# A change to a kernel

A Trainium2 kernel in Tile. Each change is traced through the code before it is run; then its result is given, and at the end why.

## The inputs

From the reference program:

~~~python
D_MODEL = 1024
BATCH = 1
SEQ = 512
DEPTH = 1
CHUNK = 64
EPS = 1e-6
D_A = D_MODEL
CONV_A = 3
D_B = D_MODEL
LRU_HEADS = 16
LRU_BW = D_B // LRU_HEADS
CONV_B = 4
LRU_C = 8.0
D_C = D_MODEL
RWKV_HEAD = 64
RWKV_HEADS = D_C // RWKV_HEAD
R_W = 64
R_A = 64
R_V = 32
R_G = 128
LNX_EPS = RWKV_HEAD * 1e-5
D_FF = 4 * D_MODEL
N_BRANCH = 3
COLS_A = 3 * D_A
COLS_B = 2 * D_B
COLS_GATE = N_BRANCH * D_MODEL
COLS_C = 3 * D_C + R_W + R_A + R_G
N_IN = COLS_A + COLS_B + COLS_GATE + COLS_C
DEPTH_2 = 2
GRID_W = 64
Q_BLOCK = 128
ROPE_THETA = 10000.0
MLA_HEADS = 8
MLA_Q_LORA = 512
MLA_KV_LORA = 256
MLA_NOPE = 64
MLA_ROPE = 32
MLA_V = 64
GQA_Q_HEADS = 8
GQA_KV_HEADS = 2
GQA_HEAD_DIM = 64
DIFF_HEADS = 8
DIFF_QK = 64
DIFF_V = 2 * DIFF_QK
REL_BUCKETS = 32
REL_MAX_DIST = 128
MOE_GROUPS = 4
MOE_EXPERTS_PER_GROUP = 8
MOE_EXPERTS = MOE_GROUPS * MOE_EXPERTS_PER_GROUP
MOE_TOP_K = 2
MOE_HIDDEN = 512
MOE_BLOCK = 128
AB_IN = sum(AB_SPLITS)
C_OUT = DIFF_HEADS * DIFF_V
def setup_inputs(seed=0):
    out = dict(first_inputs(seed))
    for name, value in second_inputs(seed + 1).items():
        if name != "x":
            out[name + "_2"] = value
    return out
def setup_inputs(seed=0):
    import zlib
    import numpy as np
    out = dict(_drawn_inputs(seed))
    spreads = {}
    factors = {'merge_b': 8.0,
     'lru_conv_b': 5.93,
     'lru_ba': 8.0,
     'lru_bi': 8.0,
     'rwkv_w2': 8.0,
     'rwkv_a0': 3.889,
     'rwkv_a2': 3.914,
     'rwkv_kk': 3.74,
     'rwkv_ka': 3.554,
     'rwkv_lnx_g': 3.142,
     'rwkv_lnx_b': 8.0,
     'norm_mix_2': 8.0,
     'norm_ffn_2': 4.076,
     'ab_q_a_norm_2': 8.0,
     'ab_w_qb_2': 3.135,
     'ab_kv_a_norm_2': 8.0,
     'ab_mla_qn_2': 8.0,
     'ab_mla_kn_2': 8.0,
     'ab_gqa_qn_2': 8.0,
     'ab_gqa_kn_2': 8.0,
     'c_qn_2': 8.0,
     'c_kn_2': 8.0,
     'c_lam_q1_2': 6.641,
     'c_lam_k1_2': 3.791,
     'c_lam_q2_2': 5.016,
     'c_lam_k2_2': 200.0,
     'c_subln_2': 8.0,
     'moe_b_group_2': 5.707,
     'moe_b_expert_2': 7.805}
    for name, (base, spread) in spreads.items():
        noise = np.random.default_rng([zlib.crc32(name.encode()), seed]).standard_normal(out[name].shape)
        drawn = base * np.exp(spread * noise) if base else spread * noise
        out[name] = __import__('jax').numpy.asarray(drawn.astype(out[name].dtype))
    for name, factor in factors.items():
        out[name] = (out[name] * factor).astype(out[name].dtype)
    return out
~~~

## The kernel

This version passes the check below. Parts that the changes do not touch are left out, as marked.

~~~python
import math
from contextlib import ExitStack
import numpy as np
import concourse.bass as bass
import concourse.tile as tile
from concourse import mybir
F32 = mybir.dt.float32
F32R = mybir.dt.float32r
I32 = mybir.dt.int32
AF = mybir.ActivationFunctionType
ALU = mybir.AluOpType
AX = mybir.AxisListType
PSUM = bass.MemoryType.PSUM
DRAM = bass.MemoryType.DRAM
P = 128
T = 512
D = 1024
NJ = D // P
# ... lines 19 to 78 left out
    return dict(ident=np.eye(P, dtype=np.float32))
# ... lines 80 to 89 left out
def split3(nc, hi, lo, full, eng_lo=None):
    nc.scalar.activation(hi, full, AF.Copy)
    (eng_lo or nc.vector).tensor_tensor(lo, full, hi.bitcast(F32), op=ALU.subtract)
# ... lines 93 to 96 left out
def row_squares(nc, K, ss, x, b, half, eng=None, junk=None):
# ... lines 98 to 102 left out
def inv_rms(nc, K, ss, b, n=D, eps=1e-6):
# ... lines 104 to 107 left out
    nc.gpsimd.tensor_tensor(r, v, K.mhalf, op=ALU.pow)
    return r
def sums(K, name):
    return K.small.tile([P, 4, 2], F32, tag="ss" + name, name="ss" + name)
# ... lines 112 to 126 left out
def plan(K, w, gate=None):
    K.plan += [(w[i], gate) for i in range(w.shape[0])]
def to_channels(nc, K, ps, xn, k):
    pt = ps.tile([P, T], F32, tag="mm", name="pt")
# ... lines 131 to 133 left out
def channels(nc, K, ps, xn, gain, shift=None, tmp=None):
    for k in range(NJ):
        pt = to_channels(nc, K, ps, xn, k)
# ... lines 137 to 151 left out
    K.chunks, K.n_chunks = g, 0
def first_block(tc, K, d, stage=9, dbg=None):
# ... lines 154 to 156 left out
    es2 = ExitStack()
# ... lines 158 to 168 left out
    hh, hl = K.hh, K.hl
# ... lines 170 to 178 left out
    V = lambda n, j: pv[:, VI[n] * NJ + j: VI[n] * NJ + j + 1]
# ... lines 180 to 186 left out
    ident = K.ident
# ... lines 188 to 239 left out
    K.plan, K.got = [(d["win"][i], None) for i in order], []
# ... lines 241 to 262 left out
    def side(g, wait=0):
        sides.append([g, wait])
    def shift(out, src, mu, om):
        nc.scalar.activation(out, src, AF.Copy, scale=om)
# ... lines 267 to 285 left out
    NB = 2
# ... lines 287 to 310 left out
        nc.gpsimd.tensor_tensor(r, r, K.mhalf.unsqueeze(1).to_broadcast([P, 4, 2]), op=ALU.pow)
# ... lines 312 to 319 left out
    def rkv(j, st):
# ... lines 321 to 362 left out
        def rest():
            rn = head_turn(rb)
            kk = ks
# ... lines 366 to 382 left out
            for hb in range(2):
# ... lines 384 to 386 left out
                for c8 in range(8):
# ... lines 388 to 390 left out
                    for h in range(2):
                        q = slice(64 * h, 64 * h + 64)
                        nc.tensor.matmul(pm[q, c8], bk[q, c].rearrange("p a l -> p (a l)"),
                                         ar[q, :, c], start=True, stop=True,
                                         tile_position=(64 * h, 64 * h))
# ... lines 396 to 400 left out
            for hb in range(2):
# ... lines 402 to 404 left out
                for c8 in range(8):
# ... lines 406 to 408 left out
                    for h in range(2):
                        q = slice(64 * h, 64 * h + 64)
                        nc.tensor.matmul(pb[q, c8], bk[q, c].rearrange("p a l -> p (a l)"), ident[q, q], start=True, stop=True,
                                         tile_position=(64 * h, 64 * h))
                nc.scalar.activation(BK[:, hb * 8:hb * 8 + 8], pb, AF.Copy)
            yield
            for hb in range(2):
# ... lines 416 to 418 left out
                for c8 in range(8):
# ... lines 420 to 422 left out
                    for h in range(2):
                        q = slice(64 * h, 64 * h + 64)
                        o = slice(64 * h + 32, 64 * h + 64)
                        nc.tensor.matmul(pb[o, c8], vs[q, c * L:(c + 1) * L], cen[q, q], start=True, stop=True,
                                         tile_position=(64 * h, 64 * h + 32))
# ... lines 428 to 439 left out
            for g in range(4):
                if g == 2:
                    yield
                for c4 in range(4):
                    c = 4 * g + c4
                    for h in range(2):
                        o2 = slice(64 * h + 32, 64 * h + 64)
                        nc.tensor.matmul(pb[h][32 * c4:32 * c4 + 32, g], MT[o2, c, 0:L], st["vz"][o2, c, jj], start=True, stop=True,
                                         tile_position=(64 * h + 32, 32 * c4))
# ... lines 449 to 464 left out
        at = tp.tile([2 * n, L, L], F32, tag="at", name="at", bufs=1)
# ... lines 466 to 507 left out
    def chain(st):
        Vz = st["vz"]
        u0 = None
        ys = [psx.tile([P, T], F32, tag="y", name="y") for _ in range(NB)]
        heads = [(jj, h, slice(64 * h, 64 * h + 64)) for jj in range(NB) for h in range(2)]
        for c in range(NCH):
            uv = Vz[:, c]
            if c:
                for jj, h, q in heads:
                    nc.tensor.matmul(psr[64 * h:64 * h + 32, 0, jj], st["MT"][jj][q, c, 0:L], u0[q, jj], start=True, stop=True,
                                     tile_position=(64 * h, 64 * h))
                uv = tp.tile([P, NB, 64], F32, tag="uv", name="uv")
                nc.vector.tensor_tensor(uv, psr[:, 0], Vz[:, c], op=ALU.add)
            if c < NCH - 1:
                for jj, h, q in heads:
                    nc.tensor.matmul(psr[q, 1, jj], st["BK"][jj][q, c], uv[q, jj], start=True, stop=True,
                                     tile_position=(64 * h, 64 * h))
# ... lines 525 to 536 left out
            u0 = un
        return ys
    gc, m_d = {}, set()
    def rwkv_out(j, st, y):
# ... lines 541 to 555 left out
        while j not in m_d:
            yield
        m_ = reload_m(j)
        while j not in gc:
            yield
        nc.vector.scalar_tensor_tensor(ysb, gc.pop(j), 1.0, ysb, op0=ALU.add, op1=ALU.mult)
        nc.gpsimd.tensor_tensor(m_, m_, ysb, op=ALU.add)
# ... lines 563 to 566 left out
    def reload_m(j):
        m_ = wtile("m")
# ... lines 569 to 588 left out
        for _ in range(3):
# ... lines 590 to 599 left out
    def abg(j):
# ... lines 601 to 634 left out
        m_ = wtile("m")
        nc.vector.scalar_tensor_tensor(m_, t, 1.0, ya, op0=ALU.add, op1=ALU.mult)
# ... lines 637 to 642 left out
        nc.gpsimd.tensor_tensor(m_, m_, hb, op=ALU.add)
# ... lines 644 to 651 left out
    def batch(b):
# ... lines 653 to 657 left out
        ys = chain(st)
# ... lines 659 to 675 left out
    for j, (tag, shape, bufs) in enumerate([("AM", [P, 4, P], 2)] * 2 + [("MV", [P, 2, 4, 64], 2)] * 2 + [("wc", [P, NCH, L + 1], 1), ("wi", [P, NCH, L + 1], 1)]):
# ... lines 677 to 688 left out
    K.grow = xp.tile([P, D], F32, name="grow")
    K.es_gm = ExitStack()
# ... lines 691 to 710 left out
        for _ in range(1 + n_tick[0] % 2):
# ... lines 712 to 754 left out
    def up(g):
        gh = gp.tile([P, G, T], F32R, tag="gh", name="gh")
        gl = gp.tile([P, G, T], F32R, tag="gl", name="gl")
        for q in range(G):
            wh, wl = weights(nc, K)
            tick()
            o = ps.tile([P, T], F32, tag="mm", name="o1")
            for k in range(NJ):
                need(K, k)
                c = slice(k * P, (k + 1) * P)
                mm3(nc, o, wh[:, c], wl[:, c], hh[:, k], hl[:, k], k == 0, k == NJ - 1)
            r = tp.tile([P, T], F32, tag="r", name="r")
            nc.scalar.activation(r, o, AF.Relu)
            nc.gpsimd.tensor_tensor(r, r, r, op=ALU.mult)
            split3(nc, gh[:, q], gl[:, q], r)
        return gh, gl
# ... lines 771 to 786 left out
    K.v1 = K.small.tile([P, 4], F32, tag="fv", name="v1", bufs=1)
# ... lines 788 to 798 left out
        for _ in mod_channels(nc, K, ps, xn, 0, 0, xnp):
# ... lines 800 to 818 left out
def lay_out_second(i):
# ... lines 820 to 828 left out
    mq, mk, gq, gk = (g(f"ab_{n}")[0] for n in ("mla_qn", "mla_kn", "gqa_qn", "gqa_kn"))
# ... lines 830 to 846 left out
def ada(tc, K, d, tp, ps):
# ... lines 848 to 850 left out
    th = K.small.tile([P, NJ], F32, tag="cth", name="cth")
# ... lines 852 to 856 left out
    K.norms = K.cg.tile([P, 4 * NJ], F32, name="norms")
    nc.sync.dma_start(K.norms, d["norms"])
    K.mod = []
    K.dgate = K.dram.tile([2, 2, D], F32, name="dgate")
    for l in range(2):
        mod = K.cg.tile([P, 6, NJ], F32, name=f"mod{l}")
        for q in range(6):
# ... lines 864 to 872 left out
            for h in range(2):
# ... lines 874 to 876 left out
                for k in range(4):
                    nc.tensor.transpose(o[:, k], acc[:, h * T + k * P:h * T + (k + 1) * P], K.ident)
# ... lines 879 to 882 left out
        K.mod.append(mod)
def mod_gain(nc, K, l, s):
    t = K.small.tile([P, NJ], F32, tag="mg", name="mg")
# ... lines 886 to 891 left out
    K.es_wp = ExitStack()
    K.wp = K.es_wp.enter_context(tc.tile_pool(name=f"wp{l}", bufs=2, side="right", reuse_waits="tile"))
# ... lines 894 to 919 left out
def tok_product(nc, K, psa, n, kper, nk, lhs, done=None):
    acc = [psa.tile([P, T], F32, tag="acc", name="acc")[:, :n] for _ in range(4)]
    for i in range(nk // kper):
        wh, wl = weights(nc, K)
        for b in range(4):
            t = slice(b * P, (b + 1) * P)
            for q in range(kper):
                k = i * kper + q
                ah, al = lhs(k)
                c = slice(q * n, (q + 1) * n)
# ... lines 930 to 937 left out
    nc.gpsimd.tensor_tensor(out, out, K.mhalf.to_broadcast(list(out.shape)), op=ALU.pow)
def residual(nc, K, psa, x, lhs, ss, side):
    n_ = [0]
    for half in range(2):
        c = slice(half * T, (half + 1) * T)
# ... lines 943 to 949 left out
def scores(nc, S, qT, kT, rows, t):
    kw = dict(tile_position=(rows.start, 0)) if rows.stop - rows.start <= 64 else {}
# ... lines 952 to 954 left out
def pipeline(n, stages):
    last = max(lag for lag, _ in stages)
# ... lines 957 to 960 left out
def attention_ab(tc, K, d, dbg=None):
# ... lines 962 to 974 left out
    hlhs = lambda k: (K.hh[:, k], K.hl[:, k])
# ... lines 976 to 980 left out
    for b, a in enumerate(tok_product(nc, K, psa, 512, 2, NJ, hlhs)):
        nc.scalar.activation(gq[:, b, 0:8].rearrange("p h e -> p (h e)"), a, AF.Copy)
    for b, a in enumerate(tok_product(nc, K, psa, 256, 4, NJ, hlhs)):
        nc.scalar.activation(gq[:, b, 8:12].rearrange("p (h q) e -> p h q e", q=2),
                             a[:, :128].rearrange("p (h e) -> p h e", e=64).unsqueeze(2).to_broadcast([P, 2, 2, 64]), AF.Copy)
        nc.scalar.activation(vg[:, b].rearrange("p h e -> p (h e)"), a[:, 128:], AF.Copy)
    def head_stats(t, nh, e, b, tag):
        sq = tp.tile([P, 16 * 96], F32, tag="sq", name="sq", bufs=1)[:, :nh * e]
        nc.scalar.activation(sq, t[:, b].rearrange("p h e -> p (h e)"), AF.Square)
        ss = K.small.tile([P, 16], F32, tag="nm", name="ss" + tag, bufs=4)[:, :nh]
        nc.vector.tensor_reduce(ss, sq.rearrange("p (h e) -> p h e", e=e), axis=AX.X, op=ALU.add)
        rr = K.small.tile([P, nh], F32, tag="rr" + tag, name="rr" + tag, bufs=4)
# ... lines 993 to 1017 left out
    for b, a in enumerate(tok_product(nc, K, psa, 512, 2, NJ, hlhs)):
        nc.scalar.activation(cq[:, b], a, AF.Copy)
        nc.scalar.activation(K.junk, cq[:, b], AF.Square, accum_out=st[:, 0, b:b + 1])
    for b, a in enumerate(tok_product(nc, K, psa, 288, 2, NJ, hlhs)):
        nc.scalar.activation(ckv[:, b], a, AF.Copy)
# ... lines 1023 to 1028 left out
    for k in range(6):
        src = cq[:, :, k * P:(k + 1) * P] if k < 4 else ckv[:, :, (k - 4) * P:(k - 3) * P]
        pt = ps.tile([P, T], F32, tag="mm", name="pt")
        for b in range(4):
            nc.tensor.transpose(pt[:, b * P:(b + 1) * P], src[:, b], K.ident)
        nc.scalar.activation(cth[:, k], pt, AF.Copy, scale=lng[:, k:k + 1])
        nc.vector.scalar_tensor_tensor(ctl[:, k], pt, lng[:, k:k + 1], cth[:, k].bitcast(F32), op0=ALU.mult, op1=ALU.subtract)
    r1 = K.small.tile([P, 16], F32, tag="nm", name="r1", bufs=4)[:, :4]
    nc.gpsimd.tensor_tensor(r1, K.v1, K.mhalf.to_broadcast([P, 4]), op=ALU.pow)
# ... lines 1038 to 1040 left out
    def heads_T(src, n, tag, scale, ps):
        pt = ps.tile([P, T], F32, tag="mm", name="ht")
        for b in range(4):
            nc.tensor.transpose(pt[:n, b * P:(b + 1) * P], src[:, b], K.ident)
        h = qt.tile([P, T], F32R, tag=tag + "h", name=tag + "h")
        lo = qt.tile([P, T], F32R, tag=tag + "l", name=tag + "l")
        nc.scalar.activation(h[:n], pt[:n], AF.Copy, scale=scale)
# ... lines 1048 to 1065 left out
    for i in range(2):
        for b, a in enumerate(tok_product(nc, K, psa, 384, 2, 4, clhs)):
            nc.scalar.activation(mq[:, b, 4 * i:4 * i + 4].rearrange("p h e -> p (h e)"), a, AF.Copy, scale=sr[:, 0, b:b + 1])
    for i in range(2):
        if i:
            prepare(0, ps)
        for b, a in enumerate(tok_product(nc, K, psa, 512, 2, 2, vlhs)):
            a4 = a.rearrange("p (h e) -> p h e", e=128)
            nc.scalar.activation(mq[:, b, 8 + 4 * i:12 + 4 * i, 0:64], a4[:, :, :64], AF.Copy, scale=sr[:, 1, b:b + 1])
            nc.scalar.activation(va[:, b, 4 * i:4 * i + 4], a4[:, :, 64:], AF.Copy, scale=sr[:, 1, b:b + 1])
# ... lines 1076 to 1084 left out
    def ahead(n):
# ... lines 1086 to 1097 left out
    def soft(n):
        u, b = n // 4, n % 4
        S = pss.tile([P, T], F32, tag="S", name="S")
        scores(nc, S, qTs[u], kTs[u], slice(64 * (u % 2), 64 * (u % 2) + 64) if u < 8 else slice(0, 96), slice(b * P, (b + 1) * P))
        nm = K.small.tile([P, 16], F32, tag="nm", name="nm", bufs=4)[:, 0:1]
        nc.vector.tensor_reduce(nm, S, axis=AX.X, op=ALU.max, negate=True)
        pr = prs[n] = pp.tile([P, T], F32, tag="pr", name="pr", bufs=4)
        s = K.small.tile([P, 1], F32, tag="s", name="s", bufs=4)
# ... lines 1106 to 1108 left out
    def turn(n):
# ... lines 1110 to 1112 left out
        pt = pst.tile([P, 4, P], F32, tag="mm", name="prT")
        for k in range(4):
            nc.tensor.transpose(pt[:, k], prs[n][:, k * P:(k + 1) * P], K.ident)
        if b % 2:
            nc.scalar.activation(PTs[u][:, :, b * P:(b + 1) * P], pt, AF.Copy)
        else:
            nc.vector.tensor_copy(PTs[u][:, :, b * P:(b + 1) * P], pt)
    def values(n):
# ... lines 1121 to 1124 left out
        for k in range(4):
            for i in range(2):
                v = vg[:, k, j // 2] if j < 4 else va[:, k, 2 * (j - 4) + i]
                nc.tensor.matmul(o[64 * i:64 * i + 64], v, PTs[2 * j + i][:, k], start=k == 0, stop=k == 3, tile_position=(0, 64 * i))
        j = (j + 4) % 8
        nc.scalar.activation(K.hh[:, j], o, AF.Copy)
        nc.vector.tensor_tensor(K.hl[:, j], o, K.hh[:, j].bitcast(F32), op=ALU.subtract)
    pipeline(64, [(0, ahead), (0, soft), (0, side), (3, turn), (4, values)])
    esB.close()
    es.close()
    K.es_gm.close()
    finish_mixer(tc, K, l, hlhs)
def plan_out(K, wo):
    for h in range(2):
        plan(K, wo[:, h], K.grow[:, h * T:(h + 1) * T])
def finish_mixer(tc, K, l, lhs):
    nc = tc.nc
    open_moe(tc, K, l)
    with tc.tile_pool(name=f"psao{l}", bufs=4, space=PSUM, reuse_waits="tile") as psa, \
            tc.tile_pool(name=f"pslo{l}", bufs=1, space=PSUM, reuse_waits="tile") as psl:
        K.ss = sums(K, "x")
        residual(nc, K, psa, K.x, lhs, K.ss, router(nc, K, l, psl))
    K.es_wp.close()
# ... lines 1148 to 1154 stand in the diff
    reset = np.tile((np.arange(4 * NE) % 4 != 0).astype(np.float32)[None], (P, 1))
    iota = np.tile(np.arange(256, dtype=np.float32)[None], (P, 1))
    sp = (np.arange(P, dtype=np.float32)[:, None] + 128 * np.arange(16, dtype=np.float32)[None])
    im8 = np.tile(np.arange(8, dtype=np.float32)[None] - 8, (P, 1))
    e64 = np.tile(64 * np.arange(NE, dtype=np.float32)[None], (P, 1))
    return dict(mo_t=np.ascontiguousarray(np.concatenate([tri, im8, e64, reset], 1)), mo_c=np.ascontiguousarray(np.concatenate([iota, sp], 1)))
def lay_out_moe(i):
    g = lambda n: np.asarray(i[n + "_2"])
    wr = []
    br = []
    for l in range(2):
        w = np.concatenate([g("moe_w_group")[l], g("moe_w_expert")[l].transpose(1, 0, 2).reshape(D, NE)], 1)
        w = np.concatenate([w, np.zeros((D, 28), w.dtype)], 1)
        wr.append(w.reshape(NJ, P, 64).transpose(1, 0, 2))
        br.append(np.concatenate([g("moe_b_group")[l], g("moe_b_expert")[l].reshape(NE)]))
    return dict(mo_wr=np.ascontiguousarray(np.stack(wr)), mo_br=np.ascontiguousarray(np.stack(br)),
                moe_w_up=g("moe_w_up"), moe_w_down=g("moe_w_down"))
def open_moe(tc, K, l):
    nc, d = tc.nc, K.d
    K.es_moe, K.es_ew = ExitStack(), ExitStack()
    K.cm = cm = K.es_moe.enter_context(tc.tile_pool(name=f"cm{l}", bufs=1, reuse_waits="tile"))
    K.ew = K.es_ew.enter_context(tc.tile_pool(name=f"ew{l}", bufs=K.new, reuse_waits="tile"))
# ... lines 1177 to 1180 left out
    K.moe = (load([P, 256 + 16], d["mo_c"], "mc"), load([P, NJ, 64], d["mo_wr"][l], "wr"), load([P, 36], d["mo_br"][l:l + 1].to_broadcast([P, 36]), "br"))
def router(nc, K, l, ps):
    mc, wr, br = K.moe
    V, S_ = nc.vector, nc.scalar
# ... lines 1185 to 1187 left out
    pl = [ps.tile([P, 4, 36], F32, tag="pl", name="pl", bufs=2) for _ in range(3)]
    part = K.cm.tile([P, 4, 36], F32, name="part")
    K.logits = le, lg = K.cm.tile([P, 4, NE], F32, name="le"), K.cm.tile([P, 4, 4], F32, name="lg")
    K.router = gain, shift, wr
    K.rows = K.cm.tile([P, 2, T], F32, name="rows")
# ... lines 1193 to 1198 left out
        V.tensor_tensor(br, br, o, op=ALU.add)
        V.tensor_tensor(wr, wr, gain.unsqueeze(2).to_broadcast([P, NJ, 64]), op=ALU.mult)
    def turn(half, b):
        pt = ps.tile([P, 4, P], F32, tag="x", name="pt", bufs=2)
        for k in range(4):
            nc.tensor.transpose(pt[:, k], x[:, b, half * T + k * P:half * T + k * P + P], K.ident)
        if half or b % 2:
            S_.activation(turned[b], pt, AF.Copy)
        else:
            V.tensor_copy(turned[b], pt)
    def mult(half, b):
        o = pl[half + b // 3 if half else 0][:, b]
        if half:
            nc.tensor.matmul(o, K.ident, part[:, b], start=True, stop=False)
        for k in range(4):
            nc.tensor.matmul(o, turned[b][:, k], wr[:, 4 * half + k, 0:36], start=half == 0 and k == 0, stop=k == 3)
        if half == 0 and b == 3:
            V.tensor_copy(part, pl[0])
# ... lines 1217 to 1219 left out
    def side(n):
# ... lines 1221 to 1228 left out
        if n >= 12:
            K.rr.append(inv_rms(nc, K, K.ss, n - 12))
# ... lines 1231 to 1241 left out
def moe(tc, K, d, l, dbg=None):
# ... lines 1243 to 1251 left out
    px = pool(f"px{l}", 2, space=PSUM, side="left")
    pu = pool(f"pu{l}", 1, space=PSUM, side="left")
    pd = pool(f"pd{l}", 1, space=PSUM, side="left")
    gk = pool(f"gk{l}", 2)
    t1 = pool1(f"mt{l}")
    V, G_, S_ = nc.vector, nc.gpsimd, nc.scalar
# ... lines 1258 to 1264 left out
    hlv = K.hl.rearrange("p k t -> p (k t)").rearrange("p (b f) -> p b f", f=D)
    def modulate(eng, out, src, k):
        if eng is S_:
            S_.activation(out, src, AF.Identity, scale=gain[:, k:k + 1], bias=shift[:, k:k + 1])
# ... lines 1269 to 1271 left out
    for b in range(4):
        for h in range(2):
            c = slice(h * T, (h + 1) * T)
            if b < 2:
                G_.tensor_scalar(hhv[:, b, c], x[:, b, c], rr[b], 0.0, op0=ALU.mult, op1=ALU.add)
            else:
                S_.activation(hhv[:, b, c], x[:, b, c], AF.Copy, scale=rr[b])
            if b < 2:
                V.scalar_tensor_tensor(hlv[:, b, c], x[:, b, c], rr[b], hhv[:, b, c].bitcast(F32), op0=ALU.mult, op1=ALU.subtract)
            else:
                t = t1.tile([P, T], F32, tag="tab", name="lo")
                G_.tensor_scalar(t, x[:, b, c], rr[b], 0.0, op0=ALU.mult, op1=ALU.add)
                G_.tensor_tensor(hlv[:, b, c], t, hhv[:, b, c].bitcast(F32), op=ALU.subtract)
# ... lines 1285 to 1294 left out
        V.tensor_reduce(mx, v, axis=AX.X, op=ALU.max)
        q = tl(m, n)
        V.tensor_tensor(q, v, bc(mx.unsqueeze(2), m, n), op=ALU.is_equal)
        V.tensor_tensor(q, q, bc(im8[:, :n].unsqueeze(1), m, n), op=ALU.mult)
        mn = tl(m)
        V.tensor_reduce(mn, q, axis=AX.X, op=ALU.min)
# ... lines 1301 to 1307 left out
    V.tensor_tensor(ohs, oh1, oh2, op=ALU.add)
# ... lines 1309 to 1314 left out
    pc = px.tile([P, 5, NE], F32, tag="c", name="pc")
# ... lines 1316 to 1319 left out
    for i, oh in enumerate((oh1, oh2)):
        V.tensor_tensor(A[:, i].rearrange("p b (g e) -> p b g e", e=8), v4(oh), og, op=ALU.mult)
    far, sl_ = tl(NE, 4), tl(NE, 4)
    V.tensor_scalar(far, rank, float(CAP), BIG, op0=ALU.is_ge, op1=ALU.mult)
    V.tensor_tensor(sl_, rank, bc(e64.unsqueeze(2), NE, 4), op=ALU.add)
    V.tensor_tensor(far, far, sl_, op=ALU.add)
    prod = tl(2, 4, NE)
    slot, slot2 = tl(2, 4, keep=True), tl(2, 4, keep=True)
    by = lambda t: bc(t.rearrange("p e b -> p b e").unsqueeze(1), 2, 4, NE)
    V.tensor_tensor(prod, A, by(far), op=ALU.mult)
    V.tensor_reduce(slot, prod, axis=AX.X, op=ALU.add)
    def gather(g, xe):
        Gm = gk.tile([P, 4, 256], F32R, tag="Gm", name="Gm", bufs=1)
        sg = slot
        if g:
            sg = K.small.tile([P, 2, 4], F32, tag="sg", name="sg")
            V.tensor_scalar(sg, slot2, -256.0 * g, None, op0=ALU.add)
        for b in range(4):
            V.tensor_scalar(Gm[:, b], iota, sg[:, 0, b:b + 1], None, op0=ALU.is_equal)
        for b in range(4):
            V.scalar_tensor_tensor(Gm[:, b], iota, sg[:, 1, b:b + 1], Gm[:, b].bitcast(F32), op0=ALU.is_equal, op1=ALU.add)
        yield
        for k2 in range(4):
            t = gk.tile([P, 2, 256], F32, tag=f"xe{k2}", name="xe", bufs=1)
            o = px.tile([P, 2, 256], F32, tag="x", name="xg")
            for i in range(2):
                c = slice((2 * k2 + i) * P, (2 * k2 + i + 1) * P)
                for b in range(4):
                    nc.tensor.matmul(o[:, i], hhv[:, b, c], Gm[:, b], start=b == 0, stop=False)
                    nc.tensor.matmul(o[:, i], hlv[:, b, c], Gm[:, b], start=False, stop=b == 3)
            for i in range(2):
                modulate(S_ if i else V, t[:, i], o[:, i], 2 * k2 + i)
            xe.append(t)
            yield
    def load_e(src, e, i):
        t = ew.tile([P, 2, D], F32, tag="ew", name="ew")
        rows = slice(2 * i * P, (2 * i + 2) * P)
        if isinstance(e, int):
            nc.sync.dma_start(t, src[l, e, rows].rearrange("(k p) f -> p k f", p=P))
        else:
            nc.sync.dma_start(t, src[l, bass.ds(e, 1), rows].rearrange("o (k p) f -> p (o k) f", p=P))
        return t
    def pair_experts(q):
        if 2 * q < FIXED:
            return 2 * q, 2 * q + 1
        return [nc.values_load(seat[0:1, e:e + 1], engines=(mybir.EngineType.SP,), min_val=0, max_val=NE - 1) for e in (2 * q, 2 * q + 1)]
    late = []
    def up(q, es2, xe, step=lambda i: None):
        held = []
        c0 = (q % 2) * P
        o = [pu.tile([P, T], F32, tag=f"u{h}", name=f"u{h}") for h in range(2)]
        for i in range(4):
            step(i)
            ws = [load_e(d["moe_w_up"], e, i) for e in es2]
# ... lines 1374 to 1381 stand in the diff
                        nc.tensor.matmul(o[h][s], xe[i][:, kk, c0 + 64 * z:c0 + 64 * z + 64], ws[z][:, kk, h * T:(h + 1) * T],
                                         start=k == 0, stop=k == NJ - 1, tile_position=(0, 64 * z))
        return o, held
    ge = tl(4, 4)
    V.tensor_tensor(ge, lg, bc(gmx.unsqueeze(2), 4, 4), op=ALU.subtract)
    S_.activation(ge, ge, AF.Exp)
    gs = tl(4)
    V.tensor_reduce(gs, ge, axis=AX.X, op=ALU.add)
    e2 = tl(4, 4)
    V.tensor_tensor(e2, m2.rearrange("p (b g) -> p b g", g=4), m1.rearrange("p (b g) -> p b g", g=4), op=ALU.subtract)
    V.tensor_tensor(e2, e2, ohg, op=ALU.mult)
    d2 = tl(4)
    V.tensor_reduce(d2, e2, axis=AX.X, op=ALU.add)
    S_.activation(d2, d2, AF.Exp)
    gate = tl(2, 4, keep=True)
    V.scalar_tensor_tensor(gs, d2, 1.0, gs, op0=ALU.add, op1=ALU.mult)
    V.reciprocal(gate[:, 0], gs)
    V.tensor_tensor(gate[:, 1], gate[:, 0], d2, op=ALU.mult)
    rows, grow = K.rows, gp.tile([P, 2, T], F32, name="grow")
    def turned(src, q):
        o = px.tile([P, T], F32, tag="c", name="rowt")
        for b in range(4):
            nc.tensor.matmul(o[:, b * P:(b + 1) * P], src[:, q, b:b + 1].to_broadcast([P, P]), K.ident, start=True, stop=True)
        return o
    def turn(n, src, q, dst):
        o = turned(src, q)
        if n % 2:
            S_.activation(dst, o, AF.Copy)
# ... lines 1410 to 1414 left out
    def past():
        pn = px.tile([P, NE], F32, tag="c", name="pn")
# ... lines 1417 to 1421 left out
        V.tensor_reduce(top, mine, axis=AX.X, op=ALU.max)
        V.scalar_tensor_tensor(mine, mine, top, e64, op0=ALU.is_equal, op1=ALU.mult)
        V.tensor_reduce(es, mine, axis=AX.X, op=ALU.max)
        V.tensor_scalar(mine, e64, es, None, op0=ALU.is_equal)
        V.tensor_scalar(top, es, -1.0, float(CAP * MORE), op0=ALU.mult, op1=ALU.add)
        V.tensor_scalar(seats, mine, top, None, op0=ALU.mult)
        V.tensor_tensor(seats[:, MORE:MORE + 1], seats[:, MORE:MORE + 1], top, op=ALU.subtract)
        V.tensor_tensor(prod, A, bc(seats.unsqueeze(1).unsqueeze(1), 2, 4, NE), op=ALU.mult)
        move = tl(2, 4)
        V.tensor_reduce(move, prod, axis=AX.X, op=ALU.add)
        V.tensor_tensor(slot2, slot, move, op=ALU.add)
        V.tensor_tensor(seats, seats, e64, op=ALU.add)
        V.tensor_scalar(seat, seats, 1.0 / CAP, None, op0=ALU.mult)
        nb = tl(NE)
        V.tensor_scalar(nb, cnt, float(CAP), None, op0=ALU.is_gt)
# ... lines 1437 to 1439 left out
        V.tensor_tensor(nbm, nb, mine, op=ALU.mult)
        V.tensor_reduce(own, nbm, axis=AX.X, op=ALU.max)
        V.tensor_scalar(own, own, 1.0, None, op0=ALU.max)
        V.tensor_tensor(nb, nb, nbm, op=ALU.subtract)
        inc = tl(NE)
        V.tensor_tensor_scan(inc, nb, nb, 0.0, op0=ALU.add, op1=ALU.bypass)
        V.tensor_scalar(inc, inc, own, None, op0=ALU.add)
        exc = tl(NE)
        V.tensor_tensor(exc, inc, nb, op=ALU.subtract)
        V.tensor_scalar(mine, mine, -1.0, 1.0, op0=ALU.mult, op1=ALU.add)
        V.tensor_tensor(exc, exc, mine, op=ALU.mult)
# ... lines 1451 to 1454 left out
        V.tensor_reduce(tabr, tab, axis=AX.X, op=ALU.add)
# ... lines 1456 to 1461 left out
        V.tensor_tensor(sl_, rank, bc(exc.unsqueeze(2), NE, 4), op=ALU.add)
        V.tensor_scalar(far, rank, float(CAP), BIG, op0=ALU.is_lt, op1=ALU.mult)
        V.tensor_tensor(sl_, sl_, far, op=ALU.subtract)
        V.tensor_tensor(prod, A, by(sl_), op=ALU.mult)
        V.tensor_reduce(oslot, prod, axis=AX.X, op=ALU.add)
    g2b = K.grow
    gate_rows(nc, K, g2b, l, 1)
    xe = []
    rows0 = gather(0, xe)
# ... lines 1471 to 1474 left out
            past()
            for q in range(2):
                turn(q, slot2, q, rows[:, q])
        if i == 2:
            for q in range(2):
                turn(q + 1, gate, q, grow[:, q])
    hidden = up(0, pair_experts(0), xe, step)
    es1.close()
    sp64 = K.cm.tile([P, 1], F32, name="sp64")
    V.tensor_copy(sp64[0:64], sp[0:64, 0:1])
    V.tensor_scalar(sp64[64:128], sp[64:128, 0:1], -64.0, None, op0=ALU.add)
    keep = dict(sp64=sp64, oslot=oslot, orow=rows, grow=grow, iota=iota, sp=sp, g2b=g2b, tabi=tabi, hhv=hhv, hlv=hlv, modulate=modulate)
    wk = pool(f"wk{l}", 2)
    def slots_of(rows, places, GT, tmp, gs1):
        for i in range(2):
            V.scalar_tensor_tensor(tmp, rows[i], places, grow[:, i], op0=ALU.is_equal, op1=ALU.mult, accum_out=gs1[:, i:i + 1])
# ... lines 1491 to 1507 stand in the diff
            pass
        pt = px.tile([P, 4, P], F32, tag="x", name="aT")
# ... lines 1510 to 1516 stand in the diff
            for kk in range(2):
                k = 2 * i + kk
                for h in range(2):
                    for z in range(2):
# ... lines 1521 to 1533 stand in the diff
                for z in range(2):
                    nc.tensor.matmul(u[a][64 * z:64 * z + 64], xo[:, k], held[k // 2][:, k % 2, a * T + z * 256:a * T + z * 256 + 256],
                                     start=k == 0, stop=k == NJ - 1, tile_position=(0, 64 * z))
# ... lines 1537 to 1572 stand in the diff
                y = wk.tile([P, T], F32, tag="sl", name="y", bufs=1)
# ... lines 1574 to 1590 stand in the diff
    with tc.manual_schedule(engines={mybir.EngineType.PE}):
        for q in range(NE // 2):
            ahead, then = [], xe
            if q % 2 and q < NE // 2 - 1:
# ... lines 1595 to 1610 stand in the diff
    es.close()
    K.es_ew.close()
    overflow(tc, K, d, l, keep | dict(xo=xo))
    es_g.close()
    if l == 0:
        open_wp(tc, K, 1)
    K.es_moe.close()
def gather_more(nc, K, og, iota, hhv, hlv, modulate, xo, new_gm, new_xr, new_ps):
    V, S_ = nc.vector, nc.scalar
    Gm = new_gm()
    for b in range(4):
        V.tensor_scalar(Gm[:, b], iota[:, :64], og[:, 0, b:b + 1], None, op0=ALU.is_equal)
    for b in range(4):
        V.scalar_tensor_tensor(Gm[:, b], iota[:, :64], og[:, 1, b:b + 1], Gm[:, b].bitcast(F32), op0=ALU.is_equal, op1=ALU.add)
    for h in range(2):
        o = new_ps()
        for b in range(4):
            for i, w in enumerate((hhv, hlv)):
                nc.tensor.matmul(o[:64], Gm[:, b], w[:, b, h * T:(h + 1) * T], start=b == 0 and i == 0, stop=b == 3 and i == 1)
        xr = new_xr()[:64]
        S_.activation(xr, o[:64], AF.Copy)
        o = new_ps().rearrange("p (c e) -> p c e", e=P)[:, :, :64]
        for c in range(4):
            nc.tensor.transpose(o[:, c], xr[:, c * P:(c + 1) * P], K.ident[:64, :64])
        for c in range(4):
            modulate(V if h else S_, xo[:, 4 * h + c], o[:, c], 4 * h + c)
def overflow(tc, K, d, l, k_):
    nc = tc.nc
    V, G_, S_ = nc.vector, nc.gpsimd, nc.scalar
    x = K.x
    oslot, orow, grow, iota, sp, g2b, tabi, hhv, hlv = (k_[n] for n in ("oslot", "orow", "grow", "iota", "sp", "g2b", "tabi", "hhv", "hlv"))
    xe = k_["xo"]
# ... lines 1643 to 1650 left out
    def block(it):
        with tc.tile_pool(name=f"ow{l}", bufs=6, reuse_waits="tile") as ow, \
                tc.tile_pool(name=f"ok{l}", bufs=1, reuse_waits="tile") as wk, \
                tc.tile_pool(name=f"op{l}", bufs=2, space=PSUM, reuse_waits="tile") as ps, \
                tc.tile_pool(name=f"oq{l}", bufs=1, space=PSUM, reuse_waits="tile") as pq:
# ... lines 1656 to 1661 left out
            sg = wk.tile([P, 2, 4], F32, name="sg")
            V.tensor_scalar(sg, oslot, sp64[:, 1:2], None, op0=ALU.subtract)
            gather_more(nc, K, sg, iota, hhv, hlv, modulate, xe, lambda: wk.tile([P, 4, 64], F32R, name="Gm"),
                        lambda: wk.tile([P, T], F32, tag="xr", name="xr", bufs=2), lambda: pq.tile([P, T], F32, tag="y", name="xg"))
            for q in range(2):
                o = pq.tile([P, T], F32, tag="y", name="rowt")
                for b in range(4):
                    nc.tensor.matmul(o[:, b * P:(b + 1) * P], oslot[:, q, b:b + 1].to_broadcast([P, P]), K.ident, start=True, stop=True)
                V.tensor_copy(orow[:, q], o)
            spq = wk.tile([P, 1], F32, name="spq")
            V.tensor_tensor(spq, sp64[:, 0:1], sp64[:, 1:2], op=ALU.add)
            gs = wk.tile([P, 2], F32, name="gs")
            GT = wk.tile([P, T], F32R, name="GT")
            tm = wk.tile([P, T], F32, name="tm")
            for i in range(2):
                V.scalar_tensor_tensor(tm, orow[:, i], spq, grow[:, i], op0=ALU.is_equal, op1=ALU.mult, accum_out=gs[:, i:i + 1])
            V.tensor_tensor(gs[:, 0:1], gs[:, 0:1], gs[:, 1:2], op=ALU.add)
            V.tensor_scalar(tm, orow[:, 0], spq, None, op0=ALU.is_equal)
            V.scalar_tensor_tensor(GT, orow[:, 1], spq, tm, op0=ALU.is_equal, op1=ALU.add)
            u = [pq.tile([P, T], F32, tag=f"u{a}", name=f"u{a}")[:, :256] for a in range(2)]
            for i in range(4):
                w = load_e(d["moe_w_up"], i)
                for kk in range(2):
                    k = 2 * i + kk
                    for a in range(2):
                        for z in range(2):
                            nc.tensor.matmul(u[a][64 * z:64 * z + 64], xe[:, k], w[:, kk, a * T + z * 256:a * T + z * 256 + 256],
                                             start=k == 0, stop=k == NJ - 1, tile_position=(0, 64 * z))
            sl = wk.tile([P, 256], F32, name="sl")
            S_.activation(sl, u[0], AF.Silu)
            V.scalar_tensor_tensor(sl, u[1], gs[:, 0:1], sl, op0=ALU.mult, op1=ALU.mult)
            pt = ps.tile([P, 2, P], F32, tag="x", name="aT")
            for c in range(2):
                nc.tensor.transpose(pt[:, c], sl[:, c * P:(c + 1) * P], K.ident)
            aT = wk.tile([P, 2, P], F32, name="aT")
            S_.activation(aT, pt, AF.Copy)
            y = pq.tile([P, T], F32, tag="y", name="y")
            for i in range(2):
                w = load_e(d["moe_w_down"], i)
                for kk in range(2):
                    for z in range(2):
                        nc.tensor.matmul(y[64 * z:64 * z + 64], aT[:, kk, 64 * i:64 * i + 64], w[:, kk, z * T:(z + 1) * T],
                                         start=i == 0 and kk == 0, stop=i == 1 and kk == 1, tile_position=(0, 64 * z))
            ys = wk.tile([P, T], F32, name="ys")
            yh = wk.tile([P, T], F32R, name="yh")
            yl = wk.tile([P, T], F32R, name="yl")
            for h in range(2):
                q = slice(64 * h, 64 * h + 64)
                V.tensor_tensor(ys[q], y[q], g2b[q, h * T:(h + 1) * T], op=ALU.mult)
            split3(nc, yh, yl, ys)
            for b in range(4):
                for h in range(2):
                    q = slice(64 * h, 64 * h + 64)
                    o = ps.tile([P, T], F32, tag="c", name="cb", bufs=3)
                    t = GT[q, b * P:(b + 1) * P]
                    nc.tensor.matmul(o, t, yh[q], start=True, stop=False, tile_position=(64 * h, 0))
                    nc.tensor.matmul(o, t, yl[q], start=False, stop=True, tile_position=(64 * h, 0))
                    c = slice(h * T, (h + 1) * T)
# ... lines 1720 to 1747 left out
def bias_rows(tc, K, d, wtile, ps):
    nc = tc.nc
    drf = K.dram.tile([8, NR], F32, name="drf")
    K.drb = K.dram.tile([8, P, NR], F32, name="drb")
    rb = wtile("rb_")
    nc.sync.dma_start(rb[:32, :8], d["rel_bias"])
    for h in range(2):
        c = slice(h * T, (h + 1) * T)
# ... lines 1756 to 1758 left out
        nc.tensor.matmul(o[:8], rb[:32, :8], oh[:32], start=True, stop=True, tile_position=(0, 0))
# ... lines 1760 to 1762 left out
def c_constants(nc, K, d, tp):
    V, S_ = nc.vector, nc.scalar
# ... lines 1765 to 1775 left out
    S_.activation(ls, ls, AF.Exp)
    nlam = K.cg.tile([P, 1], F32, name="nlam")
    V.scalar_tensor_tensor(nlam, ls[:, 1:2], -LAMBDA_INIT, ls[:, 0:1], op0=ALU.add, op1=ALU.subtract)
    K.cc = gains, sub, nlam
def mixer_c(tc, K, d, dbg=None):
    nc = tc.nc
    V, G_, S_ = nc.vector, nc.gpsimd, nc.scalar
# ... lines 1783 to 1796 left out
    hlhs = lambda k: (K.hh[:, k], K.hl[:, k])
    with tc.tile_pool(name="cxn", bufs=1, reuse_waits="tile") as xp:
# ... lines 1799 to 1804 left out
        for _ in mod_channels(nc, K, ps, xn, l, 0, xp):
            pass
# ... lines 1807 to 1811 left out
    def heads_T(src, tag, g, ps):
        pt = ps.tile([P, T], F32, tag="mm", name="ht")
        for b in range(4):
            nc.tensor.transpose(pt[:, b * P:(b + 1) * P], src[:, b], K.ident)
        h = qt.tile([P, T], F32R, tag=tag + "h", name=tag + "h")
        lo = qt.tile([P, T], F32R, tag=tag + "l", name=tag + "l")
        S_.activation(h, pt, AF.Copy, scale=g)
        V.scalar_tensor_tensor(lo, pt, g, h.bitcast(F32), op0=ALU.mult, op1=ALU.subtract)
        return h, lo
    st = {}
    def prepare(h, ps):
        gi = h // 4
        e = slice(h % 4 * 128, h % 4 * 128 + 128)
# ... lines 1825 to 1832 left out
        c.rs = K.small.tile([P, 4, 2], F32, tag="rs", name="rs", bufs=3)
        c.A = {}
    for gi in range(2):
        for wi, nm in ((0 + gi, "q"), (2 + gi, "k"), (4 + gi, "v")):
# ... lines 1837 to 1839 left out
            for b, a in enumerate(tok_product(nc, K, psa, T, 2, NJ, hlhs)):
                if b % 2 or nm != "v":
                    S_.activation(t[:, b], a, AF.Copy)
# ... lines 1843 to 1847 left out
                S_.activation(sq, t[:, b], AF.Square)
                ss = K.small.tile([P, 8], F32, tag="css", name="css")
                V.tensor_reduce(ss, sq.rearrange("p (h e) -> p h e", e=64), axis=AX.X, op=ALU.add)
                rr = K.small.tile([P, 8], F32, tag="crr", name="crr", bufs=10)
                pow_rows(nc, K, ss, 64, 1e-6, rr)
                later.append((t[:, b].rearrange("p (h e) -> p h e", e=64), rr))
            while len(later) > (0 if nm == "v" else 4):
                tv, rr = later.pop(0)
                G_.tensor_tensor(tv, tv, rr.unsqueeze(2).to_broadcast([P, 8, 64]), op=ALU.mult)
# ... lines 1857 to 1864 left out
    def ahead(n):
        if n % 4 == 2 and n // 4 < 7:
            prepare(n // 4 + 1, pst)
    def soft(n):
        c, b = st[n // 4], n % 4
        t = slice(b * P, (b + 1) * P)
        pr = []
        sm = K.small.tile([P, 2], F32, tag="sm", name="sm", bufs=4)
        for s in range(2):
            S = pss.tile([P, T], F32, tag="S", name="S")
            scores(nc, S, c.qT, c.kT, slice(64 * s, 64 * s + 64), t)
            p = pp.tile([P, T], F32, tag=f"p{s}", name=f"p{s}", bufs=3)
            mx = K.small.tile([P, 1], F32, tag="mx", name="mx", bufs=6)
            V.tensor_tensor_reduce(p, S, c.Tb[:, 384 - P * b:896 - P * b], 1.0, -3.0e38, ALU.add, ALU.max, mx)
            G_.tensor_scalar(mx, mx, -1.0, 0.0, op0=ALU.mult, op1=ALU.add)
            S_.activation(p, p, AF.Exp, bias=mx, accum_out=sm[:, s:s + 1])
            pr.append(p)
        V.reciprocal(c.rs[:, b], sm)
        rho = K.small.tile([P, 1], F32, tag="rho", name="rho", bufs=4)
        V.scalar_tensor_tensor(rho, c.rs[:, b, 1:2], sm[:, 0:1], nlam, op0=ALU.mult, op1=ALU.mult)
        c.A[b] = pp.tile([P, T], F32, tag="A", name="A", bufs=3)
        V.scalar_tensor_tensor(c.A[b], pr[1], rho, pr[0], op0=ALU.mult, op1=ALU.add)
    def turn(n):
# ... lines 1888 to 1891 left out
        for k in range(4):
            nc.tensor.transpose(pt[:, k], c.A[b][:, k * P:(k + 1) * P], K.ident)
        S_.activation(c.PT[:, :, b * P:(b + 1) * P], pt, AF.Copy)
    def values(n):
# ... lines 1896 to 1902 left out
        ss = K.small.tile([P, 4], F32, tag="oss", name="oss")
        sq = tp.tile([P, T], F32, tag="sq", name="osq")
        c.on = tp.tile([P, 4, P], F32, tag="on", name="on")
        S_.activation(c.on, o, AF.Copy)
        for b in range(4):
            S_.activation(sq[:, b * P:(b + 1) * P], c.on[:, b], AF.Square, scale=c.rs[:, b, 0:1], accum_out=ss[:, b:b + 1])
        rr = K.small.tile([P, 4], F32, tag="orr", name="orr")
        pow_rows(nc, K, ss, 128, 1e-6, rr)
        V.tensor_tensor(rr, rr, c.rs[:, :, 0], op=ALU.mult)
        G_.tensor_tensor(c.on, c.on, rr.unsqueeze(2).to_broadcast([P, 4, P]), op=ALU.mult)
    def finish(n):
# ... lines 1914 to 1917 left out
        for b in range(4):
            nc.tensor.transpose(pt[:, b * P:(b + 1) * P], st[h].on[:, b], K.ident)
# ... lines 1920 to 1932 left out
def program(tc, d, out):
    nc = tc.nc
    with ExitStack() as es:
# ... lines 1936 to 1942 left out
        K.ident = cg.tile([P, P], F32, name="ident")
# ... lines 1944 to 1949 left out
        K.hl = hp.tile([P, NJ, T], F32R, name="hl")
# ... lines 1951 to 1972 left out
~~~

## The check

Each version is built for the chip and then run in the instruction-level simulator with its race detector on. The run must end, and the outputs must be finite and agree with the reference within bounds. A version can fail by a data race, a semaphore race, a deadlock, NaN or inf, wrong values, a read of memory that it has not written, or a refusal by the build. The simulator fills memory that was never written with NaN and refuses most reads of bytes that still belong to an earlier tile. Tile gives a tile its slot at its first write; tiles of one tag take their slots in the order in which the code first writes them, while other ready work may be reordered; a deadlock over slots is found when the kernel is built.

## Change 1, to the kernel above

~~~diff
--- before.py
+++ after.py
@@ -1148,7 +1148,7 @@
 NE = 32
 CAP = 64
 FIXED = 4
-MORE = 31
+MORE = 29
 BIG = 1.0e6
 def moe_constants():
     tri = (np.arange(P)[:, None] < np.arange(P)[None, :]).astype(np.float32) - 1
@@ -1374,8 +1374,9 @@
             held.append(ws[1])
             for kk in range(2):
                 k = 2 * i + kk
-                if 1 < k < 7 and late:
-                    late.pop(0)()
+                if 1 < k < 7:
+                    for _ in range(-(-(len(late) - 3) // (7 - k))):
+                        late.pop(0)()
                 for h in range(2):
                     for z in range(2):
                         s = slice(64 * z, 64 * z + 64)
@@ -1491,17 +1492,18 @@
         V.tensor_tensor(gs1[:, 0:1], gs1[:, 0:1], gs1[:, 1:2], op=ALU.add)
         V.tensor_scalar(tmp, rows[0], places, None, op0=ALU.is_equal)
         V.scalar_tensor_tensor(GT, rows[1], places, tmp, op0=ALU.is_equal, op1=ALU.add)
-    def pair(q, xe, between, more=None):
+    def pair(q, xe, between):
+        here = q == MORE // 2
         es2 = pair_experts(q)
         gs1 = K.small.tile([P, 2], F32, tag="gs1", name="gs1")
         GT = wk.tile([P, T], F32R, tag="GT", name="GT")
         aT = wk.tile([P, 4, P], F32, tag="aT", name="aT", bufs=1)
         tmp = wk.tile([P, T], F32, tag="sl", name="tmp", bufs=1)
         slots_of((rows[:, 0], rows[:, 1]), sp[:, q:q + 1], GT, tmp, gs1)
-        o, held = up(q, es2, xe) if q else hidden
+        u, held = up(q, es2, xe) if q else hidden
         sl = wk.tile([P, T], F32, tag="sl", name="sl", bufs=1)
-        S_.activation(sl, o[0], AF.Silu)
-        V.scalar_tensor_tensor(sl, o[1], gs1[:, 0:1], sl, op0=ALU.mult, op1=ALU.mult)
+        S_.activation(sl, u[0], AF.Silu)
+        V.scalar_tensor_tensor(sl, u[1], gs1[:, 0:1], sl, op0=ALU.mult, op1=ALU.mult)
         while late:
             late.pop(0)()
         for _ in between:
@@ -1510,7 +1512,7 @@
         for k in range(4):
             nc.tensor.transpose(pt[:, k], sl[:, k * P:(k + 1) * P], K.ident)
         S_.activation(aT, pt, AF.Copy)
-        down = more(held) if more else None
+        extra = more_up(held, m_[1]) if here else None
         o = [pd.tile([P, T], F32, tag=f"d{h}", name=f"d{h}") for h in range(2)]
         for i in range(2):
             ws = [load_e(d["moe_w_down"], e, i) for e in es2]
@@ -1521,13 +1523,16 @@
                         s = slice(64 * z, 64 * z + 64)
                         nc.tensor.matmul(o[h][s], aT[:, k, s], ws[z][:, kk, h * T:(h + 1) * T],
                                          start=k == 0, stop=k == 3, tile_position=(0, 64 * z))
-            if down:
-                down(i, ws[1])
-        return GT, o
-    def more(held):
-        gs = K.small.tile([P, 2], F32, tag="gs1", name="gso")
-        GT = m_["GT"] = gk.tile([P, T], F32R, tag="xe0", name="GTo", bufs=1)
+            held.append(ws[1])
+        if here:
+            combine_more(m_[0], more_down(extra, held[4:]))
+        combine(GT, o)
+    def more_slots():
+        gs = K.small.tile([P, 2], F32, tag="gso", name="gso", bufs=1)
+        GT = gk.tile([P, T], F32R, tag="Gm", name="GTo", bufs=1)
         slots_of([turned(oslot, q) for q in range(2)], sp64, GT, wk.tile([P, T], F32, tag="sl", name="tmo", bufs=1), gs)
+        return GT, gs
+    def more_up(held, gs):
         u = [pu.tile([P, T], F32, tag=f"u{a}", name=f"uo{a}")[:, :256] for a in range(2)]
         for k in range(NJ):
             for a in range(2):
@@ -1537,36 +1542,39 @@
         sl = wk.tile([P, T], F32, tag="sl", name="slo", bufs=1)[:, :256]
         S_.activation(sl, u[0], AF.Silu)
         V.scalar_tensor_tensor(sl, u[1], gs[:, 0:1], sl, op0=ALU.mult, op1=ALU.mult)
-        aT = gk.tile([P, 2, P], F32, tag="xe1", name="aTo", bufs=1)
-        ws = []
-        def down(i, w):
-            ws.append(w)
-            if i == 0:
-                pt = px.tile([P, 4, P], F32, tag="x", name="aTo")[:, :2]
-                for c in range(2):
-                    nc.tensor.transpose(pt[:, c], sl[:, c * P:(c + 1) * P], K.ident)
-                S_.activation(aT, pt, AF.Copy)
-                m_["y"] = pu.tile([P, T], F32, tag="u0", name="yo")
-                return
-            y = m_["y"]
-            for i, w in enumerate(ws):
-                for kk in range(2):
-                    for z in range(2):
-                        nc.tensor.matmul(y[64 * z:64 * z + 64], aT[:, kk, 64 * i:64 * i + 64], w[:, kk, z * T:(z + 1) * T],
-                                         start=i == 0 and kk == 0, stop=i == 1 and kk == 1, tile_position=(0, 64 * z))
-        return down
-    m_ = {}
-    def more_out():
-        y = gk.tile([P, T], F32, tag="xe1", name="ys", bufs=1)
-        yh = gk.tile([P, T], F32R, tag="xe2", name="yho", bufs=1)
-        yl = gk.tile([P, T], F32R, tag="xe3", name="ylo", bufs=1)
+        return sl
+    def more_down(sl, ws):
+        pt = px.tile([P, 4, P], F32, tag="x", name="aTo")[:, :2]
+        for c in range(2):
+            nc.tensor.transpose(pt[:, c], sl[:, c * P:(c + 1) * P], K.ident)
+        aT = wk.tile([P, 2, P], F32, tag="aTo", name="aTo", bufs=1)
+        S_.activation(aT, pt, AF.Copy)
+        y = pu.tile([P, T], F32, tag="u0", name="yo")
+        for i, w in enumerate(ws):
+            for kk in range(2):
+                for z in range(2):
+                    nc.tensor.matmul(y[64 * z:64 * z + 64], aT[:, kk, 64 * i:64 * i + 64], w[:, kk, z * T:(z + 1) * T],
+                                     start=i == 0 and kk == 0, stop=i == 1 and kk == 1, tile_position=(0, 64 * z))
+        return y
+    def combine_more(GT, o):
+        y = wk.tile([P, T], F32, tag="sl", name="yo", bufs=1)
+        yhl = [wk.tile([P, T], F32R, tag="y" + n, name="yo" + n, bufs=1) for n in "hl"]
         for h in range(2):
             q = slice(64 * h, 64 * h + 64)
-            V.tensor_tensor(y[q], m_["y"][q], g2b[q, h * T:(h + 1) * T], op=ALU.mult)
-        split3(nc, yh, yl, y)
-        return yh, yl
-    def combine(GT, o, also=None):
-        yhl, extra = [], []
+            V.tensor_tensor(y[q], o[q], g2b[q, h * T:(h + 1) * T], op=ALU.mult)
+        split3(nc, *yhl, y, eng_lo=G_)
+        def part(b):
+            ob = [px.tile([P, T], F32, tag="c", name="cb") for _ in range(2)]
+            for i in range(2):
+                for h in range(2):
+                    q = slice(64 * h, 64 * h + 64)
+                    nc.tensor.matmul(ob[h], GT[q, b * P:(b + 1) * P], yhl[i][q], start=i == 0, stop=i == 1, tile_position=(64 * h, 0))
+            for h in range(2):
+                c = slice(h * T, (h + 1) * T)
+                V.tensor_tensor(x[:, b, c], x[:, b, c], ob[h], op=ALU.add)
+        late.extend(lambda b=b: part(b) for b in range(4))
+    def combine(GT, o):
+        yhl = []
         def part(h, b):
             c = slice(h * T, (h + 1) * T)
             if b == 0:
@@ -1574,17 +1582,10 @@
                 yhl[:] = (wk.tile([P, T], F32R, tag="y" + n, name="y" + n, bufs=1) for n in "hl")
                 V.tensor_tensor(y, o[h], g2b[:, c], op=ALU.mult)
                 split3(nc, *yhl, y, eng_lo=G_)
-                if also and h == 0:
-                    extra[:] = also()
             t = GT[:, b * P:(b + 1) * P]
             ob = px.tile([P, T], F32, tag="c", name="cb")
             nc.tensor.matmul(ob, t, yhl[0], start=True, stop=False)
-            nc.tensor.matmul(ob, t, yhl[1], start=False, stop=not extra)
-            if extra:
-                q = slice(64 * h, 64 * h + 64)
-                t = m_["GT"][q, b * P:(b + 1) * P]
-                for i in range(2):
-                    nc.tensor.matmul(ob, t, extra[i][q], start=False, stop=i == 1, tile_position=(64 * h, 0))
+            nc.tensor.matmul(ob, t, yhl[1], start=False, stop=True)
             V.tensor_tensor(x[:, b, c], x[:, b, c], ob, op=ALU.add)
         late.extend(lambda h=h, b=b: part(h, b) for h in range(2) for b in range(4))
     xo = wg
@@ -1595,16 +1596,12 @@
                 then = []
                 ahead = gather(q // 2 + 1, then)
                 next(ahead)
-            here = q == MORE // 2
             if q == 8:
                 gather_more(nc, K, oslot, iota, hhv, hlv, modulate, xo, lambda: gk.tile([P, 4, 256], F32R, tag="Gm", name="Gmo", bufs=1)[:, :, :64],
                             lambda: wk.tile([P, T], F32, tag="sl", name="xro", bufs=1), lambda: px.tile([P, T], F32, tag="x", name="xgo"))
-            combine(*pair(q, xe, [] if here else ahead, more if here else None), more_out if here else None)
-            if here:
-                while late:
-                    late.pop(0)()
-            for _ in ahead:
-                pass
+            if q == MORE // 2:
+                m_ = more_slots()
+            pair(q, xe, ahead)
             xe = then
         while late:
             late.pop(0)()
~~~

### Trace

1. The diff, in order.
 - `MORE` goes from 31 to 29, so `MORE // 2` becomes 14. The seats row and the pair index depend on it.
 - `up` pops from `late` by a formula instead of one per `k`.
 - `pair` loses `more`; `here` is `q == MORE // 2`; the result of `up` is renamed `u`; `more_up` is called after the `aT` copy; the down weights go into `held`; `combine_more` and `combine` are called inside.
 - `more_slots`: `gs` gets its own tag `gso` (bufs=1); `GTo` moves from tag `xe0` to `Gm`; the row tiles use px `c`.
 - `more_up` returns `sl`. `more_down` puts `aTo` in a new wk tag `aTo`, and `y` in pu `u0`.
 - `combine_more` uses wk tags `sl`, `yh`, `yl`, px `c`, and adds four entries to `late`. `combine` loses the extra matmuls.
 - The main loop calls `more_slots` at `q == MORE // 2` and drops the inner drains.

2. Seats with `MORE = 29`. For a busiest expert e*, `top` is 64·29 − 64·e*. `seats` holds that at e*, and `seats[:, MORE:MORE + 1]` has it subtracted. After adding `e64`, e* sits at 64·29 and expert 29 at 64·e*. If e* is 29, `top` is 0 and nothing moves. Pair 14 loads `seat` entries 28 and 29, and `held.append(ws[1])` keeps entry 29, which is e*. The lines 1417 to 1421 that form `mine` are left out. The printed uses all take the constant symbolically, so the weights and slots agree.

3. Does the pop count ever misbehave? It is ceil((len − 3)/(7 − k)) for k = 2..6. With 0 entries, k = 2 gives −(3 // 5) = 0 and k = 6 gives −3, so both ranges are empty. With 8 entries: 1, 1, 1, 1, 1, leaving 3. With 12 (pair 15): 9/5→2, leaving 10; 7/4→2, leaving 8; 5/3→2, leaving 6; 3/2→2, leaving 4; 1/1→1, leaving 3. No pop meets an empty list.

4. Which entries remain matters, because `part(1, 0)` first writes `y` in `sl` (bufs=1), and `pair` writes its own `sl` before `while late`. If `part(1, 0)` were left over, its `y` would wait for the transposes of `sl`, which PE issues later. With 8 entries, the five popped are (0,0) to (0,3) and (1,0). With 12, the nine popped are the four overflow parts and the same five. The remaining three, (1,1) to (1,3), allocate no `sl`, so that cycle cannot form.

5. Can `GTo` share `Gm` with a gather? Gathers start at odd q below 15: q = 13 runs `gather(7, then)`, whose remaining yields are consumed by `for _ in between` in pair 13. At q = 14 `ahead` is the empty list, and at q = 15 the condition `q < NE // 2 - 1` is false. `GTo` is therefore the last `Gm` tile; its first write waits for reads that PE has already queued in pair 13. `gather_more` at q = 8 lies between gathers 4 and 5. The xe tiles of gather 7, needed by pairs 14 and 15, are no longer overwritten.

6. `sl` order at q = 14: `tmo`, pair's `tmp`, `y` of (0,0), `y` of (1,0), pair's `sl`, `slo`, `yo`. `tmo` needs two px `c` tiles for the turned rows, and px has two buffers; the earlier `c` tiles were drained in pair 13. Pair's `sl` is freed by the `aT` transposes, before `more_up` is emitted. `slo` is freed by the transposes in `more_down`, before `yo`. Each release lies earlier in PE order than the following PE consumer.

7. PSUM. `more_up` takes `u0` and `u1` after pair 14's Silu and `scalar_tensor_tensor` read them. `yo` takes `u0` after `slo`'s Silu. Pair 15 takes `u0` after `combine_more` reads `o[q]`, which is emitted in pair 14. `d0` and `d1` of pair 14 are read by late entries drained in pair 15 before its down tiles. The tags and counts of px, pu and pd are unchanged.

8. In `combine_more.part`, could two row tiles hit one bank? The matmuls at `tile_position=(64 * h, 0)` write `ob[h]`, and `ob` holds two distinct px `c` tiles. The Trainium skill's PSUM page warns that different row tiles must not access the same bank at the same time; here each h has its own bank. The next trip waits for the vector additions to release each slot. The flags `start=i == 0`, `stop=i == 1` make one closed group per `ob[h]`, covering 128 partitions and 512 columns.

9. `yh`/`yl` (bufs=1): `combine_more` writes them after the drain of pair 13's parts. Entries 1 to 4 of pair 15's pops read them, and entry 5, `part(0, 0)`, writes the next pair. Order and release agree.

10. `ew` weights. `held` has four up tiles, read by `more_up` before any down load is emitted, then `held[4:]` with two down tiles, both read in `more_down`. During up, the fourth trip has up to four kept tiles plus the current ones, a peak that the earlier `held` use also had. For down, at most two are kept while the others pass. `K.new` is in lines not printed, but the requirement does not rise.

11. Names and first writes. `m_` is assigned in `moe` before `pair(14)` reads it, and `here` guards every use. `gs` is written by `slots_of` before `more_up` reads `gs[:, 0:1]`; tag `gso` has one user per layer. `oslot` and `grow` come from `step`, and `sp64` is set by copies over both halves. `xo` is filled at q = 8. `slots_of` takes row tiles in PSUM as in0 with `grow` or `tmp` in SBUF, so only one tensor operand is in PSUM.

12. Operands. `V.tensor_tensor(y[q], o[q], g2b[q, ...])` has one PSUM input. `split3(..., eng_lo=G_)` gives GpSimd `y` and `yhl[0]`, both SBUF. `GT` and `yhl` are both F32R. `aTo` is 1 KiB more per partition in wk, and `gso` is 8 bytes before padding. The totals cannot be formed from printed lines.

13. Values. `yo` rows 0 to 63 are output columns 0 to 511, rows 64 to 127 the other half, and `GT[64:128]` repeats slots 0 to 63 through `sp64`. `part` therefore adds each half to the right `c`. Each overflow token is added once, in its own pass, where formerly it shared the main accumulation; only rounding order differs. `x` is updated by VectorE in both, and Tile orders those tracked accesses.

14. Forecast: no fault is established. The riskiest new access is the shared `sl` slot during pair 15's twelve late entries; it is closed by `range(-(-(len(late) - 3) // (7 - k)))`, which pops exactly through `part(1, 0)`. The residual doubt is the 1 KiB growth in SBUF. The version should pass.

Verdict before the run: it passes the check (chance of passing: 83 in 100).

### Result

The version passed the check.

## Why change 1 passed

A near version deadlocked:

~~~text
DeadlockException: Deadlock detected!
Tile y_17588 (needed by I-17591, InstTensorTensor from kernel.py::1582) is waiting for a slot of tag 'sl' of pool 'wk0' (bufs=1); all of that tag's slots are held by sl_17581.
If the tiles on a line above must be live at the same time, raise bufs= for their tag or give some of them another tag.
  line 1965, in kernel: with tile.TileContext(nc) as tc:
~~~

From that version to this one:

~~~diff
--- before.py
+++ after.py
@@ -1375,6 +1375,7 @@
             for kk in range(2):
                 k = 2 * i + kk
-                for _ in range(min(len(late), 2 if len(late) > 8 else 1) if 1 < k < 7 else 0):
-                    late.pop(0)()
+                if 1 < k < 7:
+                    for _ in range(-(-(len(late) - 3) // (7 - k))):
+                        late.pop(0)()
                 for h in range(2):
                     for z in range(2):
~~~

`wk` tag `sl` has one slot, shared by each pair's `tmp`, its `sl`, and the `y` that the late `part(0, 0)` and `part(1, 0)` write. Pair 15 meets twelve late entries: four from `combine_more`, then eight from `combine`. `for _ in range(-(-(len(late) - 3) // (7 - k)))` pops 2, 2, 2, 2, 1, nine in all, so `part(1, 0)` runs inside `up`, before the pair's own `sl` is written. The three left need no `sl`.

The near version's `min(len(late), 2 if len(late) > 8 else 1)` pops 2, 2, 1, 1, 1, seven in all. Five remain, `part(1, 0)` among them, and it runs in `while late` after `sl` is written. Its `y` then needs the slot, which is freed only by the transposes of `sl`. PE is under `manual_schedule`, so those stand behind the matmuls of `part(1, 0)`, which wait for `y`. The message fits: `y_17588` waits for tag `sl` of pool `wk0`, held by `sl_17581`. That this is pair 15 is likely; the message does not name it. With eight entries both formulas pop five, so other pairs do not differ. The rule comes from the code and the message.

On a chip. No chip run of this version is shown, and a pass in the simulator leaves that open.

The trace in hindsight. The forecast was right. Steps 3 and 4 decided it: nine pops of twelve, with `part(1, 0)` as the last entry that must run before `sl`; step 4 described the very cycle that the near version met.

Step 10 is false in "four kept tiles plus the current ones": on the fourth trip `held.append(ws[1])` has already counted a current tile, so the total is five distinct tiles, three earlier and two current. The conclusion does not depend on it.

Steps 2, 10 and 12 rested partly on left-out lines: how `mine` is formed, `K.new`, and the space totals. The pass settles the fit of `aTo` and `gso` and the weight slots for this build.

When a change adds entries to a deferred queue drained in a fixed-order PE stream, count the pops for the longest queue and check that no entry taking a single-slot tag runs between the write of another tile in that slot and the PE instructions that free it.
